# A change to a kernel

A Trainium2 kernel in raw Bass. Each change is traced through the code before it is run; then its result is given, and at the end why.

## The inputs

From the reference program:

~~~python
D_MODEL = 1024
BATCH = 1
SEQ = 128
DEPTH = 1
DEC_BATCH = 1
DEC_SEQ = 256
PAST_LEN = 128
GRID_W = 64
D_CONV = 512
CONV_W = 3
N_GLA_HEADS = 4
HEAD_DK = 128
HEAD_DV = 128
D_GLA_K = N_GLA_HEADS * HEAD_DK
D_GLA_V = N_GLA_HEADS * HEAD_DV
GLA_RANK = 16
GLA_GATE_NORM = 16.0
GLA_CHUNK = 64
N_EXPERTS = 64
TOP_K = 8
D_EXPERT = 256
D_SHARED = 256
ROUTED_SCALE = 2.5
EPS = 1e-6
SPLIT_SIZES = (D_CONV, D_CONV, D_CONV, D_GLA_K, D_GLA_K, D_GLA_V, D_GLA_V, GLA_RANK, GLA_RANK, D_MODEL, D_MODEL)
D_IN_PROJ = sum(SPLIT_SIZES)
kernel_name = "hybrid_diffusion_conv_gla_moe_step"
_drawn_inputs = setup_inputs
def setup_inputs(seed: int = 0) -> dict:
    key = jax.random.key(seed)
    ks = jax.random.split(key, 32)
    nrm = lambda i, shape, s: jax.random.normal(ks[i], shape, jnp.float32) * s
    L = DEPTH
    return {
        "x_prompt": nrm(0, (BATCH, SEQ, D_MODEL), 1.0),
        "x_sample": nrm(1, (DEC_BATCH, DEC_SEQ, D_MODEL), 1.0),
        "state_gla": nrm(2, (DEC_BATCH, DEPTH, 2, N_GLA_HEADS, HEAD_DK, HEAD_DV), 0.5),
        "c": nrm(3, (DEC_BATCH, D_MODEL), 1.0),
        "c_ctx": nrm(4, (D_MODEL,), 1.0),
        "w_mod": nrm(5, (L, D_MODEL, 6 * D_MODEL), 0.5 * D_MODEL ** -0.5),
        "b_mod": nrm(6, (L, 6 * D_MODEL), 0.02),
        "norm1_w": 1.0 + nrm(7, (L, D_MODEL), 0.02),
        "w_in": nrm(8, (L, D_MODEL, D_IN_PROJ), D_MODEL ** -0.5),
        "conv_w": nrm(9, (L, CONV_W, D_CONV), CONV_W ** -0.5),
        "conv_b": nrm(10, (L, D_CONV), 0.02),
        "w_decay": nrm(11, (L, 2, GLA_RANK, D_GLA_K), GLA_RANK ** -0.5),
        "b_decay": nrm(12, (L, 2, D_GLA_K), 0.1),
        "gla_norm_w": 1.0 + nrm(13, (L, N_GLA_HEADS, HEAD_DV), 0.02),
        "w_br_conv": nrm(14, (L, D_CONV, D_MODEL), D_CONV ** -0.5),
        "w_br_gla": nrm(15, (L, D_GLA_V, D_MODEL), D_GLA_V ** -0.5),
        "w_out": nrm(16, (L, D_MODEL, D_MODEL), D_MODEL ** -0.5),
        "norm2_w": 1.0 + nrm(17, (L, D_MODEL), 0.02),
        "w_router": nrm(18, (L, D_MODEL, N_EXPERTS), D_MODEL ** -0.5),
        "b_router": nrm(19, (L, N_EXPERTS), 0.01),
        "w_gate_e": nrm(20, (L, N_EXPERTS, D_MODEL, D_EXPERT), D_MODEL ** -0.5),
        "w_up_e": nrm(21, (L, N_EXPERTS, D_MODEL, D_EXPERT), D_MODEL ** -0.5),
        "w_down_e": nrm(22, (L, N_EXPERTS, D_EXPERT, D_MODEL), D_EXPERT ** -0.5),
        "w_gate_s": nrm(23, (L, D_MODEL, D_SHARED), D_MODEL ** -0.5),
        "w_up_s": nrm(24, (L, D_MODEL, D_SHARED), D_MODEL ** -0.5),
        "w_down_s": nrm(25, (L, D_SHARED, D_MODEL), D_SHARED ** -0.5),
        "final_norm_w": 1.0 + nrm(26, (D_MODEL,), 0.02),
    }
def setup_inputs(seed=0):
    import zlib
    import numpy as np
    out = dict(_drawn_inputs(seed))
    spreads = {}
    factors = {'state_gla': 7.984,
     'conv_b': 21.588,
     'gla_norm_w': 17.115,
     'final_norm_w': 21.423,
     'norm2_w': 4.194}
    for name, (base, spread) in spreads.items():
        noise = np.random.default_rng([zlib.crc32(name.encode()), seed]).standard_normal(out[name].shape)
        drawn = base * np.exp(spread * noise) if base else spread * noise
        out[name] = __import__('jax').numpy.asarray(drawn.astype(out[name].dtype))
    for name, factor in factors.items():
        out[name] = (out[name] * factor).astype(out[name].dtype)
    return out
~~~

## The kernel

This version passes the check below. Parts that the changes do not touch are left out, as marked.

~~~python
from contextlib import ExitStack
import concourse.bass as bass
from concourse import mybir
F32 = mybir.dt.float32
BF16 = mybir.dt.bfloat16
I32 = mybir.dt.int32
U8 = mybir.dt.uint8
ALU = mybir.AluOpType
ACT = mybir.ActivationFunctionType
AX = mybir.AxisListType
P = 128
D = 1024
KT = D // P
CTX = 128
LAT = 256
TOK = CTX + LAT
NT = TOK // P
SEQ_OF = [0, 1, 1]
SLOTS = 96
GRID = 64
DC = 512
CT = DC // P
NH = 4
CHUNK = 64
NCH = TOK // CHUNK
RANK = 16
GATE_NORM = 16.0
NE = 64
TOPK = 8
DE = 256
ROUTED_SCALE = 2.5
EPS = 1e-6
CLAMP = 80.0 * GATE_NORM
C_U, C_GB, C_GC, C_Q, C_K, C_V, C_GO, C_LR = (512 * i for i in range(8))
C_GBC = C_LR + 2 * RANK
C_GBG = C_GBC + D
UNITS = 5
UNIT = 2048
NXS = 4
FAR = 8192.0
SCAN = {0: [0, 1, 2, 3, 4, 5], 1: [1, 0, 5, 4, 3, 2]}
LAST = {0: CHUNK - 1, 1: 0}
MID = {0: CHUNK // 2 - 1, 1: CHUNK // 2}
def plan_units():
    units = [("mod", 0, k) for k in range(KT)]
    for name in ("u", "gc", "gb", "k", "q", "v", "go"):
        units += [(name, i) for i in range(2)]
    for name in ("gbc", "gbg"):
        units += [(name, i) for i in range(4)]
    for g in (1, 2):
        units += [("mod", g, k) for k in range(KT)]
    units += [("wbc", 0), ("wbg", 0), ("wbc", 1), ("wbg", 1)]
    units += [("wo", i) for i in range(4)]
    return units
def plan_jobs():
    jobs = [("mod", 0), ("modT",), ("cols",)]
    jobs += [("xT", k) for k in range(KT)]
    jobs += [("lr",)] + [("z", d, h) for d in range(2) for h in range(NH)]
    for name in ("u", "gc", "gb", "k", "q"):
        jobs += [(name, c) for c in range(CT)]
    jobs += [("v", t) for t in range(NT)]
    jobs += [("go", c) for c in range(CT)]
    jobs += [("kt", d, h) for d in range(2) for h in range(NH)]
    for h in range(NH):
        jobs += [("sc", d, h) for d in range(2)]
        jobs += [("up", d, h, i) for d in range(2) for i in range(2)]
        jobs += [("o", h)]
        if h:
            jobs += [("ss", h - 1)]
    jobs += [("ss", NH - 1)]
    jobs += [("gbc", n) for n in range(KT)] + [("gbg", n) for n in range(KT)]
    for g in (1, 2):
        jobs += [("mod", g)]
    jobs += [("bg1", s, i) for s in range(2) for i in range(2)]
    for n in range(KT):
        jobs += [("mc", n), ("mg", n)]
    jobs += [("out", i, t) for i in range(2) for t in range(NT)]
    jobs += [("bg2", s, i) for s in range(2) for i in range(2)]
    for s in range(2):
        for i in range(2):
            jobs += [("ba", s, i), ("bb", s, i)]
    jobs += [("h2T", k) for k in range(KT)]
    jobs += [("r", t) for t in range(NT)]
    jobs += [("sgu", t) for t in range(NT)]
    jobs += [("pos", t) for t in range(NT)] + [("cnt",)]
    jobs += [("shT", t) for t in range(NT)]
    jobs += [("sy", t, i) for t in range(NT) for i in range(2)]
    return jobs
def program(nc, x_prompt, x_sample, state_gla, c, c_ctx, w_mod, b_mod, norm1_w, w_in, conv_w, conv_b,
            w_decay, b_decay, gla_norm_w, w_br_conv, w_br_gla, w_out, norm2_w, w_router, b_router,
            w_gate_e, w_up_e, w_down_e, w_gate_s, w_up_s, w_down_s, final_norm_w,
            y_prompt, y_sample, new_state):
    units = plan_units()
    unit_at = {u: n for n, u in enumerate(units)}
    jobs = plan_jobs()
    bank_of = {j: n % 8 for n, j in enumerate(jobs)}
    turn_of = {j: n // 8 for n, j in enumerate(jobs)}
    h2_dram = nc.dram_tensor("h2_rows", [TOK, D], F32).ap()
    rows_dram = nc.dram_tensor("expert_rows", [TOK * TOPK, D], F32).ap()
    with ExitStack() as ctx:
        def sem(name):
            return ctx.enter_context(nc.semaphore(name))
        SIZE = 53200
        arena = ctx.enter_context(nc.sbuf_tensor("arena", [P, SIZE], F32))
        banks = [ctx.enter_context(nc.psum_tensor(f"bank{i}", [P, 512], F32)) for i in range(8)]
        top = [0]
        def take(n):
            a = top[0]
            top[0] += n
            assert top[0] <= SIZE, (top[0], SIZE)
            return a
        def at(a, *shape):
            n = 1
            for s in shape:
                n *= s
            v = arena[:, a:a + n]
            if len(shape) == 2:
                return v.rearrange("p (a b) -> p a b", b=shape[1])
            if len(shape) == 3:
                return v.rearrange("p (a b c) -> p a b c", b=shape[1], c=shape[2])
            if len(shape) == 4:
                return v.rearrange("p (a b c d) -> p a b c d", b=shape[1], c=shape[2], d=shape[3])
            return v
# ... lines 124 to 126 left out
        conv_rows = CTX + 2 + (LAT // GRID) * (GRID + 2)
        u_sb = at(a_mix, CT, TOK)
        gated_u = at(a_mix + 1536, CT, conv_rows)
        gb_sb = at(a_mix + 1536 + CT * conv_rows, CT, TOK)
        kT = at(a_mix, NH, TOK)
        qT = at(a_mix + 1536, NH, TOK)
        v_sb = at(a_mix + 3072, NT, DC)
        merged = at(a_mix, KT, TOK)
        y_conv = at(take(1536), CT, TOK)
        y_gla = at(take(1536), NH, TOK)
        rms_o = at(take(1536), NH, TOK)
# ... lines 138 to 176 left out
        def score_tile(n):
            return at(a_x + 3 * NE * n, NT, NE)
# ... lines 179 to 197 left out
        place = at(a_rows + 960, NT, NE)
# ... lines 199 to 207 left out
        before = arena[:, take(64):top[0]].bitcast(BF16)
# ... lines 209 to 221 left out
        scond = at(take(16), 2, KT)
# ... lines 223 to 232 left out
        S = {n: sem(n) for n in sem_names}
# ... lines 234 to 236 left out
        def bank(job):
            return banks[bank_of[job]]
        def full(eng, job):
            eng.wait_ge(bank_full[bank_of[job]], turn_of[job] + 1)
        def drained(eng, job):
            eng.wait_ge(bank_free[bank_of[job]], turn_of[job] + 1)
        def free(ins, job):
            ins.then_inc(bank_free[bank_of[job]], 1)
        w_in0, w_mod0 = w_in[0], w_mod[0]
        w_in_col = {"u": C_U, "gb": C_GB, "gc": C_GC, "q": C_Q, "k": C_K, "v": C_V, "go": C_GO,
                    "gbc": C_GBC, "gbg": C_GBG}
        def last_job(u):
            if u[0] == "mod":
                return ("mod", u[1])
            if u[0] in ("wbc", "wbg"):
                return ("m" + u[0][2], 4 * u[1] + 3)
            if u[0] == "wo":
                return ("out", u[1] // 2, NT - 1)
            if u[0] == "v":
                return ("v", NT - 1)
            return (u[0], 2 * u[1] + 1)
        def unit_source(u):
            if u[0] == "mod":
                return w_mod0[:, u[1] * 2048:(u[1] + 1) * 2048].rearrange("(p k) n -> k p n", k=KT)[u[2]]
            if u[0] in ("wbc", "wbg"):
                w = (w_br_conv if u[0] == "wbc" else w_br_gla)[0]
                return w[:, u[1] * 512:(u[1] + 1) * 512].rearrange("(k p) n -> p k n", p=P)
            if u[0] == "wo":
                return w_out[0][:, u[1] * 256:(u[1] + 1) * 256].rearrange("(k p) n -> p k n", p=P)
            c0 = w_in_col[u[0]] + 256 * u[1]
            return w_in0[:, c0:c0 + 256].rearrange("(k p) n -> p k n", p=P)
        def unit_view(u):
            n = unit_at[u]
            v = ring[:, n % UNITS, :]
            if u[0] == "mod":
                return v
            if u[0] in ("wbc", "wbg"):
                return v.rearrange("p (k n) -> p k n", k=4)
            return v.rearrange("p (k n) -> p k n", k=KT)
# ... lines 276 to 279 left out
        X = []
# ... lines 281 to 285 left out
        def load_expert(eng, x, e, u):
            for n, w in enumerate((w_gate_e, w_up_e)):
                eng.dma_start(expert_w[:, u, UNIT * n:UNIT * n + UNIT].rearrange("p (k f) -> p k f", k=KT),
                              w[0, bass.ds(e, 1)].rearrange("a (k p) f -> p (a k) f", p=P)).then_inc(x["w_in"][u], 16)
            eng.dma_start(expert_w[:, u, 2 * UNIT:3 * UNIT].rearrange("p (k n) -> p k n", k=2),
                          w_down_e[0, bass.ds(e, 1)].rearrange("a (k p) n -> p (a k) n", p=P)).then_inc(x["w_in"][u], 16)
        def is_first(e):
            return isinstance(e, int) and e == 0
        def is_second(e):
            return isinstance(e, int) and e == 1
        def earlier_in(n, e, u, each):
            return (e - u % n) * (each // n)
        def spill(eng, body):
            eng.wait_ge(S["tokens_ready"], 1)
            most = eng.value_load(most_i[0:1, 0:1], min_val=0, max_val=TOK)
            for c in range(1, TOK // SLOTS):
                with eng.If(most > SLOTS * c):
                    body(eng, X[1], c)
        def sp_spill(sp, x, c):
            sp.wait_ge(X[0]["y_done"], NE)
            with sp.Fori(0, NE) as e:
                sp.wait_ge(x["y_done"], e + (1 + NE * (c - 1)))
                load_expert(sp, x, e, 0)
# ... lines 309 to 366 left out
            def link(ins):
                chain["count"] += 1
                ins.then_inc(x["dve_chain"], 1)
                dve.wait_ge(x["dve_chain"], chain["count"])
# ... lines 371 to 381 left out
        def gather_rows(pool, x, b, copied):
            pool.wait_ge(x["index_copied"], copied)
            pool.sem_inc(x["index_seen"], 1)
            pool.indirect_dma_start(out=x_g[b][0:SLOTS, :], out_offset=None, in_=h2_dram,
                                    in_offset=bass.IndirectOffsetOnAxis(ap=current[0:SLOTS, b:b + 1], axis=0),
                                    bounds_check=bound["gather"], oob_is_err=False).then_inc(x["gathered"][b], 16)
        def scatter_rows(pool, x, b, copied):
            pool.wait_ge(x["index_copied"], copied)
            pool.sem_inc(x["index_seen"], 1)
            pool.indirect_dma_start(out=rows_dram,
                                    out_offset=bass.IndirectOffsetOnAxis(ap=current[0:SLOTS, 4 + b:5 + b], axis=0),
                                    in_=y_e[b][0:SLOTS, :], in_offset=None,
                                    bounds_check=bound["scatter"], oob_is_err=False).then_inc(x["scattered"][b], 16)
        bound, chain = {}, {"count": 0}
        def rows_to_features(pe, b):
            for k in range(KT):
                ins = pe.transpose(banks[k // 4][:, P * (k % 4):P * (k % 4) + SLOTS],
                                   x_g[b][0:SLOTS, P * k:P * k + P], ident[0:SLOTS, 0:SLOTS])
            return ins
        def gate_up_products(pe, b, u):
            w = expert_w[:, u, 0:2 * UNIT].rearrange("p (m k f) -> p m k f", m=2, f=DE)
            for m in range(2):
                for f in range(2):
                    c = P * (2 * m + f)
                    for k in range(KT):
                        ins = pe.matmul(banks[2 + b][:, c:c + SLOTS], w[:, m, k, P * f:P * f + P],
                                        x_T[:, b, k, 0:SLOTS], start=(k == 0), stop=(k == KT - 1))
            return ins
        def down_products(pe, b, u):
            w = expert_w[:, u, 2 * UNIT:3 * UNIT].rearrange("p (k n) -> p k n", k=2)
            for k in range(2):
                for i in range(2):
                    ins = pe.matmul(banks[5 + i][0:SLOTS, :], actT_e[:, b, P * k:P * k + SLOTS],
                                    w[:, k, 512 * i:512 * i + 512], start=(k == 0), stop=(k == 1))
            return ins
        def blocks(a):
            return a.rearrange("p (k s) -> p k s", s=P)[:, :, 0:SLOTS]
        def x_copy_source(i):
            return blocks(banks[i][:, :])
        def silu_product(dve, b):
            return dve.tensor_tensor(blocks(actT_e[:, b, :]), blocks(sil_e[:, b, :]),
                                     blocks(banks[2 + b][:, DE:2 * DE]), ALU.mult)
        def silu_of(act, b):
            return act.activation(blocks(sil_e[:, b, :]), blocks(banks[2 + b][:, 0:DE]), ACT.Silu)
        def weighted_a(dve, b, e):
            return dve.tensor_scalar(y_e[b][0:SLOTS, 0:512], banks[5][0:SLOTS, :], wt[0:SLOTS, bass.ds(e, 1)], None,
                                     ALU.mult)
        def weighted_b(act, b, e):
            return act.activation(y_e[b][0:SLOTS, 512:1024], banks[6][0:SLOTS, :], ACT.Copy,
                                  scale=wt[0:SLOTS, bass.ds(e, 1)])
# ... lines 432 to 468 left out
        def pe_experts(pe, x):
            def transpose_x(e, u):
                pe.wait_ge(x["gathered"][u], earlier_in(4, e, u, 16) + 16)
                if not is_first(e):
                    pe.wait_ge(x["xT_a"], e)
                    pe.wait_ge(x["xT_b"], e)
                rows_to_features(pe, u).then_inc(x["xtr_done"], 1)
            def gate_up(e, u):
                pe.wait_ge(x["w_in"][u], earlier_in(4, e, u, 48) + 48)
                pe.wait_ge(x["xT_a"], e + 1)
                pe.wait_ge(x["xT_b"], e + 1)
                if not is_first(e) and not is_second(e):
                    pe.wait_ge(x["act_done"], e - 1)
                gate_up_products(pe, u % 2, u).then_inc(x["gu_done"], 1)
            def down(e, u):
                pe.wait_ge(x["act_done"], e + 1)
                if not is_first(e):
                    pe.wait_ge(x["y_a"], e)
                    pe.wait_ge(x["y_b"], e)
                down_products(pe, u % 2, u).then_inc(x["y_done"], 1)
            transpose_x(0, 0)
            transpose_x(1, 1)
            gate_up(0, 0)
            def step(e, u, gate=True, rows=True):
                if gate:
                    gate_up(e + 1, (u + 1) % 4)
                if rows:
                    transpose_x(e + 2, (u + 2) % 4)
                down(e, u)
# ... lines 498 to 504 left out
        def act_experts(act, x):
            def silu(e, u):
                act.wait_ge(x["gu_done"], e + 1)
                if not is_first(e) and not is_second(e):
                    act.wait_ge(x["act_done"], e - 1)
                silu_of(act, u % 2).then_inc(x["sil_done"], 1)
            def x_half(e, u):
                act.wait_ge(x["xtr_done"], e + 1)
                if not is_first(e) and not is_second(e):
                    act.wait_ge(x["gu_done"], e - 1)
                act.activation(x_T[:, u % 2, 4:8, 0:SLOTS], x_copy_source(1), ACT.Copy)\
                    .then_inc(x["xT_b"], 1)
            def y_half(e, u):
                act.wait_ge(x["y_done"], e + 1)
                if not isinstance(e, int) or e >= 4:
                    act.wait_ge(x["scattered"][u], earlier_in(4, e, u, 16))
                weighted_b(act, u, e).then_inc(x["y_b"], 1)
            x_half(0, 0)
            x_half(1, 1)
            silu(0, 0)
            def step(e, u, gate=True, rows=True):
                if gate:
                    silu(e + 1, (u + 1) % 4)
                if rows:
                    x_half(e + 2, (u + 2) % 4)
                y_half(e, u)
# ... lines 531 to 537 left out
        def dve_experts(dve, x):
            def gated(e, u):
                dve.wait_ge(x["sil_done"], e + 1)
                if not is_first(e) and not is_second(e):
                    dve.wait_ge(x["y_done"], e - 1)
                silu_product(dve, u % 2).then_inc(x["act_done"], 1)
            def x_half(e, u):
                dve.wait_ge(x["xtr_done"], e + 1)
                if not is_first(e) and not is_second(e):
                    dve.wait_ge(x["gu_done"], e - 1)
                dve.tensor_copy(x_T[:, u % 2, 0:4, 0:SLOTS], x_copy_source(0)).then_inc(x["xT_a"], 1)
            def y_half(e, u):
                dve.wait_ge(x["y_done"], e + 1)
                if not isinstance(e, int) or e >= 4:
                    dve.wait_ge(x["scattered"][u], earlier_in(4, e, u, 16))
                weighted_a(dve, u, e).then_inc(x["y_a"], 1)
            x_half(0, 0)
            x_half(1, 1)
            gated(0, 0)
            def step(e, u, gate=True, rows=True):
                if gate:
                    gated(e + 1, (u + 1) % 4)
                if rows:
                    x_half(e + 2, (u + 2) % 4)
                y_half(e, u)
# ... lines 563 to 569 left out
        def pool_experts(pool, link):
# ... lines 571 to 575 left out
            def gather(e, u):
                if not isinstance(e, int) or e >= 4:
                    pool.wait_ge(x["xtr_done"], e - 3)
                pool.tensor_copy(current[:, u:u + 1], gather_i[:, bass.ds(e, 1)]).then_inc(x["index_copied"], 1)
                gather_rows(pool, x, u, copies(e, 0))
            def scatter(e, u):
                pool.wait_ge(x["y_a"], e + 1)
                pool.wait_ge(x["y_b"], e + 1)
                pool.tensor_copy(current[:, 4 + u:5 + u], scatter_i[:, bass.ds(e, 1)]).then_inc(x["index_copied"], 1)
                scatter_rows(pool, x, u, copies(e, 1))
            def copies(e, which):
                if which == 1:
                    if isinstance(e, int):
                        return min(e + 4, NE) + e + 1
                    return 2 * e + 5
                if isinstance(e, int):
                    return e + 1 + max(e - 3, 0)
                return 2 * e - 2
            for u in range(3):
                gather(u, u)
            def step(e, u, rows=True):
                if rows:
                    gather(e + 3, (u + 3) % 4)
                scatter(e, u)
# ... lines 600 to 610 left out
        def vector_part_a(dve, link):
# ... lines 612 to 628 left out
            dve.wait_ge(S["mod_b_in"], 16 * 8)
            def mod_bias(g):
                job = ("mod", g)
                full(dve, job)
                for q in range(4):
                    r = slice(32 * q, 32 * q + 2)
                    ins = dve.tensor_tensor(mod_rows[r, g, :], bank(job)[r, :], mod_rows[r, g, :], ALU.add)
                free(ins, job)
                drained(dve, job)
# ... lines 638 to 655 left out
            for k in range(0, KT, 2):
                job = ("xT", k)
                full(dve, job)
                for s, (a, b) in enumerate(((0, CTX), (CTX, TOK))):
                    ins = dve.tensor_scalar(hT[:, k, a:b], bank(job)[:, a:b], scale1[:, k, s:s + 1],
                                            modT[:, k // 4, k % 4, s:s + 1], ALU.mult, ALU.add)
# ... lines 662 to 680 left out
            def chunks(f, d):
                return f[:, d].rearrange("p h (c t) -> p (h c) t", t=CHUNK)
# ... lines 683 to 697 left out
            def rows_of(a):
                return (a[:, 0:CTX], a[:, CTX + 2:].rearrange("p (r t) -> p r t", t=GRID + 2)[:, :, 0:GRID])
            for n in range(CT):
                job = ("gc", n)
                full(dve, job)
                drained(dve, ("u", n))
# ... lines 704 to 709 left out
                drained(dve, job)
            for n in range(CT):
                line = gated_u[:, n, :]
                w = conv_rows - 2
                link(dve.tensor_scalar(conv_acc[:, 0:w], line[:, 1:w + 1], cols[:, 20 + n:21 + n], cols[:, 28 + n:29 + n],
                                       ALU.mult, ALU.add))
                for tap, off in ((0, 0), (2, 2)):
                    link(dve.scalar_tensor_tensor(out=conv_acc[:, 0:w], in0=line[:, off:off + w],
                                                  scalar=cols[:, 16 + 4 * tap + n:17 + 4 * tap + n],
                                                  in1=conv_acc[:, 0:w], op0=ALU.mult, op1=ALU.add))
                drained(dve, ("gb", n))
                ctx_row, lat_rows = rows_of(conv_acc)
                dve.tensor_tensor(y_conv[:, n, 0:CTX], ctx_row, gb_sb[:, n, 0:CTX], ALU.mult)
                link(dve.tensor_tensor(y_conv[:, n, CTX:TOK].rearrange("p (r t) -> p r t", t=GRID), lat_rows,
                                       gb_sb[:, n, CTX:TOK].rearrange("p (r t) -> p r t", t=GRID), ALU.mult))
            dve.sem_inc(S["conv_done"], 1)
            for d in range(2):
                for n, f in enumerate((tail_f, key_f, qry_f, cum)):
                    dve.wait_ge(S["exp_ready"], 4 * d + n + 1)
                    src, job = (kT, ("k", NH - 1)) if n < 2 else (qT, ("q", NH - 1))
                    drained(dve, job)
                    dve.tensor_tensor(f[:, d], f[:, d], src, ALU.mult).then_inc(S["fac_ready"], 1)
            dve.wait_ge(S["state_in"], 16)
            def norms(h):
                job = ("ss", h)
                full(dve, job)
                ins = dve.tensor_scalar(rms_o[:, h, :], bank(job)[:, 0:TOK], 1.0 / P, EPS, ALU.mult, ALU.add)
                free(ins, job)
                drained(dve, job)
            for h in range(NH):
                for d in range(2):
                    job = ("sc", d, h)
                    full(dve, job)
                    if h >= 2:
                        full(dve, ("o", h - 2))
                    free(dve.copy_predicated(masked[:, h % 2, d, :], mask[d], bank(job)[:, 0:TOK]), job)
                for d in range(2):
                    scan, w = SCAN[d], 4 * d + h
# ... lines 748 to 752 left out
                    def step(out, old, n):
                        return dve.scalar_tensor_tensor(out=out, in0=old, scalar=decay[n], in1=up[n],
                                                        op0=ALU.mult, op1=ALU.add)
# ... lines 756 to 763 left out
                dve.wait_ge(S["sq_ready"], h + 1)
                drained(dve, ("go", h))
                ins = dve.scalar_tensor_tensor(out=y_gla[:, h, :], in0=bank(job)[:, 0:TOK], scalar=cols[:, 32 + h:33 + h],
                                               in1=y_gla[:, h, :], op0=ALU.mult, op1=ALU.mult)
                free(ins, job)
                drained(dve, job)
                if h:
                    norms(h - 1)
            dve.sem_inc(S["state_done"], 1)
            norms(NH - 1)
            dve.sem_inc(S["ro_ready"], 1)
            dve.wait_ge(S["sqrt_ready"], 1)
            link(dve.reciprocal(rms_o, rms_o))
            link(dve.tensor_tensor(y_gla, y_gla, rms_o, ALU.mult))
            dve.sem_inc(S["gla_ready"], 1)
            mod_bias(1)
            mod_bias(2)
            dve.wait_ge(S["norm2_in"], 16 * 4)
            for q in range(2):
                r = slice(32 * q, 32 * q + 2)
                link(dve.scalar_tensor_tensor(out=mod_rows[r, 2, :], in0=mod_rows[r, 2, :], scalar=1.0,
                                              in1=norm2_rows[r, :], op0=ALU.add, op1=ALU.mult))
            dve.sem_inc(S["mod_ready"], 1)
            for n in range(KT):
                job = ("mc", n)
                full(dve, job)
                drained(dve, ("gbc", n))
                ins = dve.tensor_tensor(merged[:, n, :], bank(job)[:, 0:TOK], g_conv[:, n, :], ALU.mult)
                free(ins, job)
                job = ("mg", n)
                full(dve, job)
                drained(dve, ("gbg", n))
# ... lines 796 to 927 left out
        def _(sp):
            for n, u in enumerate(units):
                if n >= UNITS:
                    old = units[n - UNITS]
                    if old[0] == "mod" and old[2] < KT - 1:
                        sp.wait_ge(S["mod_unit_used"], (KT - 1) * old[1] + old[2] + 1)
                    else:
                        full(sp, last_job(old))
                sp.dma_start(unit_view(u), unit_source(u)).then_inc(unit_in[n % UNITS], 16)
            sp.wait_ge(S["state_done"], 1)
            sp.dma_start(new_state[0, 0].rearrange("w h k v -> k (w h) v"), new_st).then_inc(S["out_done"], 16)
# ... lines 939 to 967 left out
            def link(ins):
                count[0] += 1
                ins.then_inc(S["pool_chain"], 1)
                pool.wait_ge(S["pool_chain"], count[0])
# ... lines 972 to 997 left out
        def _(act):
            count = [0]
            def link(ins):
                count[0] += 1
                ins.then_inc(S["act_chain"], 1)
                act.wait_ge(S["act_chain"], count[0])
            act.dma_start(scond[:, 0, :], c_ctx.rearrange("(p k) -> p k", k=KT)).then_inc(S["small_in"], 16)
            act.dma_start(scond[:, 1, :], c.rearrange("b (p k) -> (b p) k", k=KT)).then_inc(S["small_in"], 16)
            act.dma_start(xn[:, 0, :], x_prompt[0]).then_inc(S["x_in"], 16)
            act.dma_start(xn[:, 1:3, :], x_sample[0].rearrange("(t p) d -> p t d", p=P)).then_inc(S["x_in"], 16)
# ... lines 1008 to 1063 left out
            for name, dst, scale in (("k", kT, 1.0), ("q", qT, float(P) ** -0.5)):
                for n in range(CT):
                    full(act, (name, n))
                    free(act.activation(dst[:, n, :], bank((name, n))[:, 0:TOK], ACT.Copy, scale=scale), (name, n))
            for t in range(NT):
                full(act, ("v", t))
                free(act.activation(v_sb[:, t, :], bank(("v", t))[:, :], ACT.Copy), ("v", t))
            for n in range(CT):
                full(act, ("go", n))
                free(act.activation(y_gla[:, n, :], bank(("go", n))[:, 0:TOK], ACT.Silu), ("go", n))
            for d in range(2):
                for h in range(NH):
                    full(act, ("kt", d, h))
                    free(act.activation(k_tail[:, d, h, :], bank(("kt", d, h))[:, 0:TOK], ACT.Copy), ("kt", d, h))
            for h in range(NH):
                full(act, ("o", h))
                if h >= 2:
                    act.wait_ge(bank_full[bank_of[("ss", h - 2)]], turn_of[("ss", h - 2)] + 1)
                act.activation(squares[:, h % 2, :], bank(("o", h))[:, 0:TOK], ACT.Square).then_inc(S["sq_ready"], 1)
            act.wait_ge(S["ro_ready"], 1)
# ... lines 1084 to 1135 left out
                    .then_inc(S["final_sq"], 1)
                act.wait_ge(S["routed_ready"], 2 * t + 2)
                act.activation(stat[:, t + 6:t + 7], stat[:, t:t + 1], ACT.Sqrt).then_inc(S["final_sqrt"], 1)
        @block.tensor
        def _(pe):
            used = [0]
            def arrived(u):
                n = unit_at[u]
                pe.wait_ge(unit_in[n % UNITS], 16 * (n // UNITS + 1))
            def start(job):
                if turn_of[job]:
                    pe.wait_ge(bank_free[bank_of[job]], turn_of[job])
                return bank(job)
            def finish(ins, job):
                ins.then_inc(bank_full[bank_of[job]], 1)
            def modulation(g):
                job = ("mod", g)
                ps = start(job)
                for k in range(KT):
                    u = ("mod", g, k)
                    arrived(u)
                    for q in range(4):
                        ins = pe.matmul(ps[32 * q:32 * q + 2, :], scond[:, :, k], unit_view(u)[:, 512 * q:512 * q + 512],
                                        start=(k == 0), stop=(k == KT - 1))
                    if k == KT - 1:
                        finish(ins, job)
                    else:
                        ins.then_inc(S["mod_unit_used"], 1)
            def project(name, ncols):
                for n in range(ncols):
                    job, u = (name, n), (name, n // 2)
                    ps = start(job)
                    arrived(u)
                    w = unit_view(u)
                    for k in range(KT):
                        ins = pe.matmul(ps[:, 0:TOK], w[:, k, P * (n % 2):P * (n % 2) + P], hT[:, k, :],
                                        start=(k == 0), stop=(k == KT - 1))
                    finish(ins, job)
            pe.wait_ge(S["cond_ready"], 1)
            modulation(0)
            pe.wait_ge(S["consts"], 1)
            pe.wait_ge(S["mod_ready"], 1)
            job = ("modT",)
            ps = start(job)
            for b in range(4):
                ins = pe.transpose(ps[:, P * b:P * b + P], mod_rows[:, 0, P * b:P * b + P], ident)
            finish(ins, job)
            job = ("cols",)
            ps = start(job)
            pe.wait_ge(S["small_in"], 16 * 8)
            finish(pe.transpose(ps[:, 0:44], rows_in[0:44, :], ident[0:44, 0:44]), job)
            pe.wait_ge(S["xn_ready"], 1)
            for k in range(KT):
                job = ("xT", k)
                ps = start(job)
                for t in range(NT):
                    ins = pe.transpose(ps[:, P * t:P * t + P], xn[:, t, P * k:P * k + P], ident)
                finish(ins, job)
            job = ("lr",)
            ps = start(job)
            pe.wait_ge(S["lr_in"], 16)
            for k in range(KT):
                drained(pe, ("xT", k))
                ins = pe.matmul(ps[0:32, 0:TOK], lrw[:, k, :], hT[:, k, :], start=(k == 0), stop=(k == KT - 1))
            finish(ins, job)
            drained(pe, ("lr",))
            pe.wait_ge(S["wd_in"], 32)
            for d in range(2):
                for h in range(NH):
                    job = ("z", d, h)
                    ps = start(job)
                    finish(pe.matmul(ps[:, 0:TOK], wd[0:32, d, P * h:P * h + P], lrT[0:32, :], start=True, stop=True), job)
            for name in ("u", "gc", "gb", "k", "q"):
                project(name, CT)
            for t in range(NT):
                job = ("v", t)
                ps = start(job)
                for i in range(2):
                    arrived(("v", i))
                    w = unit_view(("v", i))
                    for k in range(KT):
                        ins = pe.matmul(ps[:, 256 * i:256 * i + 256], hT[:, k, P * t:P * t + P], w[:, k, :],
                                        start=(k == 0), stop=(k == KT - 1))
                finish(ins, job)
            project("go", CT)
            for d in range(2):
                for h in range(NH):
                    job = ("kt", d, h)
                    ps = start(job)
                    pe.wait_ge(S["fac_ready"], 4 * d + 1)
                    for t in range(NT):
                        ins = pe.transpose(ps[:, P * t:P * t + P], tail_f[:, d, h, P * t:P * t + P], ident)
                    finish(ins, job)
            pe.wait_ge(S["fac_ready"], 8)
            pe.wait_ge(S["state_in"], 16)
            drained(pe, ("v", NT - 1))
            def sums(h):
                job = ("ss", h)
                ps = start(job)
                pe.wait_ge(S["sq_ready"], h + 1)
                finish(pe.matmul(ps[:, 0:TOK], ones, squares[:, h % 2, :], start=True, stop=True), job)
            for h in range(NH):
                for d in range(2):
                    job = ("sc", d, h)
                    ps = start(job)
                    for t in range(NT):
                        ins = pe.matmul(ps[:, P * t:P * t + P], key_f[:, d, h, P * t:P * t + P],
                                        qry_f[:, d, h, P * t:P * t + P], start=True, stop=True)
                    finish(ins, job)
                for d in range(2):
                    drained(pe, ("kt", d, h))
                    for i in range(2):
                        job = ("up", d, h, i)
                        ps = start(job)
                        for ch in sorted(ch for ch in SCAN[d][:5] if ch % 2 == i):
                            r = CHUNK * i
                            ins = pe.matmul(ps[:, P * (ch // 2):P * (ch // 2) + P],
                                            k_tail[r:r + CHUNK, d, h, P * (ch // 2):P * (ch // 2) + P],
                                            v_sb[r:r + CHUNK, ch // 2, P * h:P * h + P], start=True, stop=True)
                        finish(ins, job)
                job = ("o", h)
                ps = start(job)
                for d in range(2):
                    drained(pe, ("sc", d, h))
                    for t in range(NT):
                        pe.matmul(ps[:, P * t:P * t + P], v_sb[:, t, P * h:P * h + P],
                                  masked[:, h % 2, d, P * t:P * t + P],
                                  start=(d == 0 and t == 0), stop=False, skip_group_check=True)
                for d in range(2):
                    for i in range(2):
                        drained(pe, ("up", d, h, i))
                    scan = SCAN[d]
                    w = 4 * d + h
                    starts = [(scan[1], states[:, w, 0, :]), (scan[2], state0[:, w, :]), (scan[3], states[:, w, 1, :]),
                              (scan[4], states[:, w, 2, :]), (scan[5], states[:, w, 3, :])]
                    for n, (ch, st) in enumerate(starts):
                        ins = pe.matmul(ps[:, CHUNK * ch:CHUNK * ch + CHUNK], st,
                                        cum[:, d, h, CHUNK * ch:CHUNK * ch + CHUNK],
                                        start=False, stop=(d == 1 and n == 4), skip_group_check=True)
                finish(ins, job)
                if h:
                    sums(h - 1)
            sums(NH - 1)
            project("gbc", KT)
            project("gbg", KT)
            for g in (1, 2):
                modulation(g)
            pe.wait_ge(S["mod_ready"], 2)
            for s in range(2):
                for i in range(2):
                    job = ("bg1", s, i)
                    ps = start(job)
                    finish(pe.matmul(ps[:, :], sel[32 * i:32 * i + 2, s, :], mod_rows[32 * i:32 * i + 2, 1, :],
                                     start=True, stop=True), job)
            pe.wait_ge(S["gla_ready"], 1)
            for n in range(KT):
                for name, y in (("c", y_conv), ("g", y_gla)):
                    job, u = ("m" + name, n), ("wb" + name, n // 4)
                    ps = start(job)
                    arrived(u)
                    w = unit_view(u)
                    for k in range(CT):
                        ins = pe.matmul(ps[:, 0:TOK], w[:, k, P * (n % 4):P * (n % 4) + P], y[:, k, :],
                                        start=(k == 0), stop=(k == CT - 1))
                    finish(ins, job)
            pe.wait_ge(S["merged_ready"], 1)
            for i in range(2):
                for t in range(NT):
                    job = ("out", i, t)
                    ps = start(job)
                    for j in range(2):
                        u = ("wo", 2 * i + j)
                        arrived(u)
                        w = unit_view(u)
                        for k in range(KT):
                            ins = pe.matmul(ps[:, 256 * j:256 * j + 256], merged[:, k, P * t:P * t + P], w[:, k, :],
                                            start=(k == 0), stop=(k == KT - 1))
                    finish(ins, job)
            for s in range(2):
                for i in range(2):
                    job = ("bg2", s, i)
                    ps = start(job)
                    r = 32 * (2 + i)
                    finish(pe.matmul(ps[:, :], sel[r:r + 2, s, :], mod_rows[r:r + 2, 2, :], start=True, stop=True), job)
            for s in range(2):
                for i in range(2):
                    job = ("ba", s, i)
                    ps = start(job)
                    r = 32 * i
                    finish(pe.matmul(ps[:, :], sel[r:r + 2, s, :], mod_rows[r:r + 2, 2, :], start=True, stop=True), job)
                    job = ("bb", s, i)
                    ps = start(job)
                    r = 32 * (2 + i)
                    finish(pe.matmul(ps[:, :], sel[r:r + 2, s, :], mod_rows[r:r + 2, 1, :], start=True, stop=True), job)
            pe.wait_ge(S["h2_ready"], 1)
            for k in range(KT):
                job = ("h2T", k)
                ps = start(job)
                for t in range(NT):
                    ins = pe.transpose(ps[:, P * t:P * t + P], h2[:, t, P * k:P * k + P], ident)
                finish(ins, job)
            for k in (KT - 2, KT - 1):
                drained(pe, ("h2T", k))
            pe.wait_ge(S["router_in"], 32)
            for t in range(NT):
                job = ("r", t)
                ps = start(job)
                for k in range(KT):
                    ins = pe.matmul(ps[:, 0:NE], hT[:, k, P * t:P * t + P], wr[:, k, :], start=(k == 0), stop=(k == KT - 1))
                finish(ins, job)
            pe.wait_ge(S["shared_in"], 48)
            for t in range(NT):
                job = ("sgu", t)
                ps = start(job)
                for k in range(KT):
                    ins = pe.matmul(ps[:, :], hT[:, k, P * t:P * t + P],
                                    shared_w[:, 0:2, DE * k:DE * k + DE], start=(k == 0), stop=(k == KT - 1))
                finish(ins, job)
            pe.wait_ge(S["chosen_ready"], 1)
            for t in range(NT):
                job = ("pos", t)
                ps = start(job)
                for u in range(t):
                    pe.matmul(ps[:, 0:NE], ones_b, chosen_b[:, u, :], start=(u == 0), stop=False)
                finish(pe.matmul(ps[:, 0:NE], before, chosen_b[:, t, :], start=(t == 0), stop=True), job)
            job = ("cnt",)
            ps = start(job)
            for t in range(NT):
                ins = pe.matmul(ps[:, 0:NE], ones_b, chosen_b[:, t, :], start=(t == 0), stop=(t == NT - 1))
            finish(ins, job)
            for t in range(NT):
                job = ("shT", t)
# ... lines 1368 to 1387 left out
        def _(dve):
            count = [0]
            def link(ins):
                count[0] += 1
                ins.then_inc(S["dve_chain"], 1)
                dve.wait_ge(S["dve_chain"], count[0])
            vector_part_a(dve, link)
            vector_part_b(dve, link)
_INS = ["x_prompt", "x_sample", "state_gla", "c", "c_ctx", "w_mod", "b_mod", "norm1_w", "w_in", "conv_w", "conv_b",
        "w_decay", "b_decay", "gla_norm_w", "w_br_conv", "w_br_gla", "w_out", "norm2_w", "w_router", "b_router",
        "w_gate_e", "w_up_e", "w_down_e", "w_gate_s", "w_up_s", "w_down_s", "final_norm_w"]
_OUTS = [((1, CTX, D), "float32"), ((1, LAT, D), "float32"), ((1, 1, 2, NH, P, P), "float32")]
def kernel(**inputs):
# ... lines 1401 to 1406 left out
    for name in _INS:
        a = _np.ascontiguousarray(inputs[name])
        arrays[f"in_{name}_dram"] = a
        args.append(nc.dram_tensor(f"in_{name}_dram", a.shape, _mybir.dt.from_np(a.dtype), kind="ExternalInput").ap())
    for i, (shape, dtype) in enumerate(_OUTS):
        dt = _mybir.dt.from_np(_np.dtype(dtype))
        args.append(nc.dram_tensor(f"out_{i}_dram", shape, dt, kind="ExternalOutput").ap())
# ... lines 1414 to 1417 left out
~~~

## The check

Each version is built for the chip and then run in the instruction-level simulator with its race detector on. The run must end, and the outputs must be finite and agree with the reference within bounds. A version can fail by a data race, a semaphore race, a deadlock, NaN or inf, wrong values, a read of memory that it has not written, or a refusal by the build. The simulator fills memory that was never written with NaN and refuses most reads of bytes that still belong to an earlier tile.

## Change 1, to the kernel above

~~~diff
--- before.py
+++ after.py
@@ -41,14 +41,18 @@
 SCAN = {0: [0, 1, 2, 3, 4, 5], 1: [1, 0, 5, 4, 3, 2]}
 LAST = {0: CHUNK - 1, 1: 0}
 MID = {0: CHUNK // 2 - 1, 1: CHUNK // 2}
+def mods_after(unit):
+    places = [("u", 0), ("u", 1), ("gc", 0), ("gc", 1), ("gc", 1), ("gb", 0), ("gb", 1), ("gb", 1),
+              ("k", 0), ("k", 1), ("k", 1), ("q", 0), ("q", 1), ("q", 1), ("v", 1), ("v", 1)]
+    return [("mod", 1 + n // KT, n % KT) for n, place in enumerate(places) if place == unit]
 def plan_units():
     units = [("mod", 0, k) for k in range(KT)]
     for name in ("u", "gc", "gb", "k", "q", "v", "go"):
-        units += [(name, i) for i in range(2)]
+        for i in range(2):
+            units += [(name, i)]
+            units += mods_after((name, i))
     for name in ("gbc", "gbg"):
         units += [(name, i) for i in range(4)]
-    for g in (1, 2):
-        units += [("mod", g, k) for k in range(KT)]
     units += [("wbc", 0), ("wbg", 0), ("wbc", 1), ("wbg", 1)]
     units += [("wo", i) for i in range(4)]
     return units
@@ -69,8 +73,6 @@
             jobs += [("ss", h - 1)]
     jobs += [("ss", NH - 1)]
     jobs += [("gbc", n) for n in range(KT)] + [("gbg", n) for n in range(KT)]
-    for g in (1, 2):
-        jobs += [("mod", g)]
     jobs += [("bg1", s, i) for s in range(2) for i in range(2)]
     for n in range(KT):
         jobs += [("mc", n), ("mg", n)]
@@ -93,8 +95,13 @@
     units = plan_units()
     unit_at = {u: n for n, u in enumerate(units)}
     jobs = plan_jobs()
-    bank_of = {j: n % 8 for n, j in enumerate(jobs)}
-    turn_of = {j: n // 8 for n, j in enumerate(jobs)}
+    bank_of, turn_of = {("mod", 1): 6, ("mod", 2): 7}, {("mod", 1): 0, ("mod", 2): 0}
+    taken = [0] * 6 + [1] * 2
+    early = jobs.index(("go", CT - 1)) + 1
+    for n, j in enumerate(jobs):
+        bank_of[j] = n % 6 if n < early else (n - early) % 8
+        turn_of[j] = taken[bank_of[j]]
+        taken[bank_of[j]] += 1
     h2_dram = nc.dram_tensor("h2_rows", [TOK, D], F32).ap()
     rows_dram = nc.dram_tensor("expert_rows", [TOK * TOPK, D], F32).ap()
     with ExitStack() as ctx:
@@ -1148,19 +1155,17 @@
                 return bank(job)
             def finish(ins, job):
                 ins.then_inc(bank_full[bank_of[job]], 1)
-            def modulation(g):
-                job = ("mod", g)
-                ps = start(job)
-                for k in range(KT):
-                    u = ("mod", g, k)
-                    arrived(u)
-                    for q in range(4):
-                        ins = pe.matmul(ps[32 * q:32 * q + 2, :], scond[:, :, k], unit_view(u)[:, 512 * q:512 * q + 512],
-                                        start=(k == 0), stop=(k == KT - 1))
-                    if k == KT - 1:
-                        finish(ins, job)
-                    else:
-                        ins.then_inc(S["mod_unit_used"], 1)
+            def modulation(u):
+                job, k = ("mod", u[1]), u[2]
+                ps = bank(job) if k else start(job)
+                arrived(u)
+                for q in range(4):
+                    ins = pe.matmul(ps[32 * q:32 * q + 2, :], scond[:, :, k], unit_view(u)[:, 512 * q:512 * q + 512],
+                                    start=(k == 0), stop=(k == KT - 1), skip_group_check=True)
+                if k == KT - 1:
+                    finish(ins, job)
+                else:
+                    ins.then_inc(S["mod_unit_used"], 1)
             def project(name, ncols):
                 for n in range(ncols):
                     job, u = (name, n), (name, n // 2)
@@ -1171,8 +1176,12 @@
                         ins = pe.matmul(ps[:, 0:TOK], w[:, k, P * (n % 2):P * (n % 2) + P], hT[:, k, :],
                                         start=(k == 0), stop=(k == KT - 1))
                     finish(ins, job)
+                    if n % 2:
+                        for m in mods_after(u):
+                            modulation(m)
             pe.wait_ge(S["cond_ready"], 1)
-            modulation(0)
+            for k in range(KT):
+                modulation(("mod", 0, k))
             pe.wait_ge(S["consts"], 1)
             pe.wait_ge(S["mod_ready"], 1)
             job = ("modT",)
@@ -1217,6 +1226,9 @@
                         ins = pe.matmul(ps[:, 256 * i:256 * i + 256], hT[:, k, P * t:P * t + P], w[:, k, :],
                                         start=(k == 0), stop=(k == KT - 1))
                 finish(ins, job)
+            for i in range(2):
+                for m in mods_after(("v", i)):
+                    modulation(m)
             project("go", CT)
             for d in range(2):
                 for h in range(NH):
@@ -1278,8 +1290,6 @@
             sums(NH - 1)
             project("gbc", KT)
             project("gbg", KT)
-            for g in (1, 2):
-                modulation(g)
             pe.wait_ge(S["mod_ready"], 2)
             for s in range(2):
                 for i in range(2):
~~~

### Trace

1. The diff, hunk by hunk.
 - `mods_after` is new: it gives each projection unit zero to two `("mod", 1|2, k)` weight units to follow it.
 - `plan_units` moves the 16 `mod` 1 and 2 units from after `gbg` to between `u` and `v`. This touches ring slots and `unit_in`.
 - `plan_jobs` drops `("mod", 1)` and `("mod", 2)`.
 - `bank_of`/`turn_of` fix those two jobs in banks 6 and 7 at turn 0. The jobs up to the last `go` use banks 0 to 5, and later jobs use all 8.
 - `modulation` now takes one unit, calls `start` only at k = 0, and sets `skip_group_check`.
 - `project` and the code after the `v` loop call it. The old late loop is removed from PE. No DVE hunk is present.

2. Unit order. Positions 0-7 are `mod` 0. Then u0 8, m1.0 9, u1 10, m1.1 11, gc0 12, m1.2 13, gc1 14, m1.3 15, m1.4 16, gb0 17, m1.5 18, gb1 19, m1.6 20, m1.7 21, k0 22, m2.0 23, k1 24, m2.1 25, m2.2 26, q0 27, m2.3 28, q1 29, m2.4 30, m2.5 31, v0 32, v1 33, m2.6 34, m2.7 35, go0 36, go1 37. PE consumes them in that order: `project` reaches odd n at the end of unit `n // 2`, and the `v` job takes v0 and v1 before m2.6. The `places` list has 16 entries and every place is a unit that PE passes, so no unit is loaded without being used.

3. Can the SP ring wait be met by the wrong increment? For position 16 the old unit is 11, m1.1, and the wait is `mod_unit_used >= 7*1 + 1 + 1 = 9`. PE gives 7 from `mod` 0, then m1.0 and m1.1, making 9 exactly after m1.1. Position 26 replaces position 21, m1.7, through `full(sp, ("mod", 1))`, that is `bank_full[6] >= 1`. Nothing else increments `bank_full[6]` before that, since the early jobs stop at bank 5. Position 40 replaces 35, m2.7, with `bank_full[7] >= 1`, again the first increment. The ring count holds.

4. Accumulation across interleaved work. Bank 6 collects m1.0 to m1.7 while projections run in banks 0 to 5. `start=(k == 0)` clears bits in that bank and the written quadrant only: the Trainium skill's PSUM page gives the zero region as the 2 KiB bank by the quadrants written. The four q outputs start at partitions 0, 32, 64 and 96, one quadrant each, so none clears another. No projection up to `go` touches bank 6 or 7, so the partial sums survive. `scond` and the ring view are legal matmul operands, as before.

5. Job numbering. 1 + 1 + 1 + 8 + 1 + 8 gives 20 jobs through `z`; five projections of 4 make 40; `v` adds 3 and `go` 4. So `early` = 47. Jobs 0-46 on six banks leave `taken` at 8 for banks 0-4, 7 for bank 5, and 1 for banks 6 and 7, the initial value covering the fixed `mod` jobs. `("u", 0)` is job 20: bank 2, turn 3. The `kt` jobs are n - early = 0 to 7: `("kt",0,0)` bank 0 turn 8, `("kt",1,0)` bank 4 turn 8, `("kt",1,1)` bank 5 turn 7, `("kt",1,2)` bank 6 turn 1, `("kt",1,3)` bank 7 turn 1.

6. Is bank 6 released in time for `("kt",1,2)`? PE runs `start(job)`: `if turn_of[job]: pe.wait_ge(bank_free[bank_of[job]], turn_of[job])`, so it waits for `bank_free[6] >= 1`. That increment must come from the turn 0 holder, `("mod", 1)`. The printed release is in `mod_bias(g)`: `full(dve, job)`, four adds, `free(ins, job)`. Its calls for g = 1 and 2 stand in `vector_part_a` after `dve.sem_inc(S["gla_ready"], 1)`, and no hunk touches them.

7. What must DVE pass before `mod_bias(1)`? In order: the `fac_ready` loop, `state_in`, then for h = 0 `job = ("sc", 0, 0)` with `full(dve, job)`. `("sc",0,0)` is n - early = 8, bank 0 turn 9, so DVE waits for `bank_full[0] >= 10`. PE issues the `sc` matmuls only after the whole `kt` loop: its next statements are the waits on `fac_ready`, `state_in` and `("v", NT - 1)`, then the `for h` loop. The `kt` loop includes `("kt",1,2)`.

8. Could another release fill `bank_free[6]` first? By the mapping, the jobs in bank 6 are `("mod", 1)`, then `("kt",1,2)`, and later ones. ACT frees `("kt",1,2)` only after `full(act, ("kt", 1, 2))`, which needs `bank_full[6] >= 2`; PE has given 1. Later bank 6 jobs come after it on PE. Part of `vector_part_a` is left out, around lines 638 to 655 and elsewhere. An unseen earlier `mod_bias(1)` would have hung the passing version, in which job `("mod", 1)` ran on PE after `gbg`, hence after the scores and `ss` sums; it would also add the rows twice. So that escape is closed by the printed order.

9. Following the stop through. PE completes `("kt",1,1)` and halts at `bank_free[6] >= 1`. DVE completes all eight `fac_ready` increments, since kT and qT were drained earlier, then halts at `bank_full[0] >= 10`. ACT copies kt up to (1,1), then halts at `full` of `("kt",1,2)`. SP holds loads behind `full` of jobs that PE has not reached. Pool feeds none of these bank semaphores in printed lines. The cycle is PE waiting for DVE's `mod_bias(1)`, and DVE waiting for PE's scores. It does not depend on timing.

10. Remaining places. `pe.wait_ge(S["mod_ready"], 2)` before `bg1` is still fed by DVE after `mod_bias(2)`, and is never reached. The fixed banks 0 to 6 of the expert phase depend on waits partly left out; they come far later than the stop. Before the stop, projection jobs on six banks wait on releases of earlier jobs by DVE and ACT; `("z", …)` and `("u", …)` releases rest on left-out lines, but none of them can involve bank 6.

11. Weighing. Ring order, semaphore counts and PSUM accumulation hold. Banks 6 and 7 are held from the projections until DVE adds the bias, while the rotation hands them to `("kt",1,2)` and `("kt",1,3)`, which DVE's own path to that bias needs. The forecast is a hang on every schedule, met before any output is complete.

Verdict before the run: it deadlocks (chance of passing: 3 in 100).

### Result

The version deadlocked.

~~~text
DeadlockException: Deadlock detected!
simulate(): machine quiescent with 11 timeline(s) still parked — deadlock:
  Core 0: PE waits for ACT, ACT waits for PE.
  The program has branches, so an instruction said to be still to come may never run.
  Core 0: PE is stuck at I-1801 (EventSemaphore, just before kernel.py:1239): bank_free6 (Sem170) is 0 and must be >= 1. ACT I-904 (Activation, kernel.py:1084) would add 1, but ACT is stuck at it; 15 more instructions would add to it.
  Core 0: ACT is stuck at I-904 (Activation, kernel.py:1084): bank_full6 (Sem162) is 1 and must be >= 2. PE I-1804 (Matmult, kernel.py:1239) would add 1, but comes 3 instructions after I-1801, where PE is stuck; 14 more instructions would add to it.
  Core 0: SP is stuck at I-134 (DMACopy, kernel.py:943): bank_full1 (Sem157) is 9 and must be >= 14. PE I-1820 (Matmult, kernel.py:1254) would add 1, but comes 15 instructions after I-1801, where PE is stuck; 13 more instructions would add to it.
  Core 0: PL is stuck at I-367 (EventSemapho
~~~

## Trying a fix

Steps 6, 7 and 9 found this: PE's `bank_free6` wait, 0 against 1, needs DVE's `mod_bias(1)`. ACT I-904, awaiting `bank_full6` 2, is the wrong releaser. The message is cut before any DVE line. `("mod", 2)` holds bank 7 for `("kt", 1, 3)` likewise, so both calls must precede DVE's score wait.

~~~diff
--- before.py
+++ after.py
@@ -737,4 +737,6 @@
                     drained(dve, job)
                     dve.tensor_tensor(f[:, d], f[:, d], src, ALU.mult).then_inc(S["fac_ready"], 1)
+            mod_bias(1)
+            mod_bias(2)
             dve.wait_ge(S["state_in"], 16)
             def norms(h):
@@ -784,6 +786,4 @@
             link(dve.tensor_tensor(y_gla, y_gla, rms_o, ALU.mult))
             dve.sem_inc(S["gla_ready"], 1)
-            mod_bias(1)
-            mod_bias(2)
             dve.wait_ge(S["norm2_in"], 16 * 4)
             for q in range(2):
~~~

After all eight `fac_ready` increments, DVE needs only PE's `mod` products, which finish after `v` and before `go`. PE needs nothing further from DVE to reach them, so banks 6 and 7 are released before `("kt", 1, 2)`. Each bias is still added once, ahead of the second `mod_ready`. The remaining risk is the later bank numbering, shifted by one, against the left-out waits before the expert phase's fixed banks; these likely go by job name. Chance of passing: 82 in 100.

The patched version passed the check.

The pass confirms that DVE can add both biases before `state_in`, and that the shifted bank numbering meets the left-out expert waits, where the forecast had guessed; no chip ran it. "which finish after `v` and before `go`" holds for `("mod", 2)`; `("mod", 1)` ends after `gb`. The patch cures the fault and keeps all of the change. DVE's first score wait already lay behind both products on PE, so the moved waits put DVE behind no PE work that its next step did not already need. By the printed order `mod_bias(1)` could also stand after `conv_done`.

## Why change 1 failed

The rule is the code's own semaphore order: `start(job)` may wait only for a release whose engine can reach it without work that PE issues after that wait. Before the change, the `mod` 1 and 2 jobs ran on PE after `gbg`, in ordinary rotation, and DVE's late calls matched that place.

The Trainium skill's page on hangs lists unsatisfiable waits as a cause, so a chip would stop too (not run).

The trace in hindsight. Steps 5 to 7 decided it: the bank and turn of `("kt", 1, 2)`, the release in `mod_bias(1)`, and that call behind the score wait. The counts 47, 8/7/1, 10 and 9 recount correctly. The message also bears out that SP is held.

One side remark is inexact: step 1 puts the 16 units "between `u` and `v`", but the last two follow `("v", 1)`, as step 2 lists. Step 10's "fixed banks 0 to 6" is inexact too: the printed expert code shows banks 0, 1, 2, 3, 5 and 6. The outcome rests on neither.

Step 8 faced left-out DVE lines and closed them by argument; the patched version, which only moves the two calls and passes, supports it. Step 10 rested partly on left-out releases, and PE reaching `("kt", 1, 2)` settles those needed earlier.

To carry over. When a change moves a PSUM job on PE or gives it another bank, find the engine call that releases the bank, and check that nothing ahead of that call waits for the bank's next user or for PE work queued behind it.
